# A change to a kernel

A Trainium2 kernel in raw Bass. Each change is traced through the code before it is run; then its result is given, and at the end why.

## The inputs

From the reference program:

~~~python
D_MODEL = 1024
BATCH = 1
SEQ = 256
DEPTH = 2
HEAD_DIM = 64
A_HEADS = 6
A_KV_HEADS = 2
A_GROUP = A_HEADS // A_KV_HEADS
A_WIDTH = A_HEADS * HEAD_DIM
CMP_BLOCK = 32
CMP_STRIDE = 16
SEL_BLOCK = 64
N_SELECT = 16
WINDOW = 512
NSA_Q_BLOCK = 64
FORCE = 1e4
B_HEADS = 4
B_WIDTH = B_HEADS * HEAD_DIM
CONV_K = 4
MLSTM_CHUNK = 64
C_HEADS = 6
C_NOPE = 64
C_ROPE = 32
C_V = 64
C_WIDTH = C_HEADS * C_V
Q_RANK = 192
KV_RANK = 128
ROPE_THETA = 10000.0
ATTN_Q_BLOCK = 128
D_MIX = A_WIDTH + B_WIDTH + C_WIDTH
REL_BUCKETS = 32
REL_MAX_DIST = 128
N_GROUPS = 4
EXPERTS_PER_GROUP = 8
N_EXPERTS = N_GROUPS * EXPERTS_PER_GROUP
TOP_K_INNER = 2
D_EXPERT = 256
EPS = 1e-6
NEG = -1e30
IN_SPLITS = (A_WIDTH, 3 * 2 * A_KV_HEADS * HEAD_DIM, 3 * A_HEADS,
             2 * B_WIDTH, B_WIDTH, 2 * B_HEADS, B_WIDTH,
             Q_RANK, KV_RANK, C_ROPE)
D_IN = 384 + 768 + 18 + 512 + 256 + 8 + 256 + 192 + 128 + 32
kernel_name = 'hybrid_nsa_mlstm_mla_hmoe'
~~~

The reference program's inputs, by name, type and shape:

~~~text
x: float32 [1, 256, 1024]
positions: int32 [1, 256]
rel_bias: float32 [32, 6]
norm1_g: float32 [2, 1024]
w_in: float32 [2, 1024, 2554]
nsa_cmp_pe: float32 [2, 2, 32, 64]
nsa_cmp_w1: float32 [2, 2, 32, 64, 64]
nsa_cmp_w2: float32 [2, 2, 64, 64]
nsa_q_norm: float32 [2, 64]
nsa_k_norm: float32 [2, 64]
nsa_out_norm: float32 [2, 384]
mlstm_conv: float32 [2, 4, 512]
mlstm_i_bias: float32 [2, 4]
mlstm_f_bias: float32 [2, 4]
mlstm_out_norm: float32 [2, 256]
mla_q_a_norm: float32 [2, 192]
mla_w_uq: float32 [2, 192, 576]
mla_kv_a_norm: float32 [2, 128]
mla_w_ukv: float32 [2, 128, 768]
mla_qk_norm: float32 [2, 2, 96]
mla_out_norm: float32 [2, 384]
w_out: float32 [2, 1024, 1024]
norm2_g: float32 [2, 1024]
moe_w_group: float32 [2, 1024, 4]
moe_b_group: float32 [2, 4]
moe_w_expert: float32 [2, 1024, 32]
moe_b_expert: float32 [2, 32]
moe_w_gate: float32 [2, 32, 1024, 256]
moe_w_up: float32 [2, 32, 1024, 256]
moe_w_down: float32 [2, 32, 256, 1024]
~~~

## The kernel

This version passes the check below. Parts that the changes do not touch are left out, as marked.

~~~python
from contextlib import ExitStack
import concourse.bass as bass
from concourse import mybir
ALU = mybir.AluOpType
ACT = mybir.ActivationFunctionType
AX = mybir.AxisListType
F32 = mybir.dt.float32
I32 = mybir.dt.int32
U32 = mybir.dt.uint32
P = 128
D = 1024
KM = D // P
SEQ = 256
CH = SEQ // P
DEPTH = 2
HD = 64
AH, AKV = 6, 2
AG = AH // AKV
AW = AH * HD
BH = 4
BW = BH * HD
CHD = 6
NOPE, ROPE = 64, 32
QK = NOPE + ROPE
QR, KVR = 192, 128
QRC = QR // 2
CMP_L, CMP_S = 32, 16
NCMP = (SEQ - CMP_L) // CMP_S + 1
CONV_K = 4
NG, EPG = 4, 8
NE = NG * EPG
FE = 256
NSLOT = 2 * SEQ
WIN = 128
EPS = 1e-6
NEG = -1e30
LOWEST = -3.0e38
BIASW = 384
C_KV, C_GATE, C_BQK, C_BV = AW, 1152, 1170, 1682
O_BV = C_BV - 512
O_IF, O_O, O_DQ = O_BV + BW, O_BV + BW + 8, O_BV + 2 * BW + 8
O_DKV, O_KR, PROJ = O_DQ + QR, O_DQ + QR + KVR, O_DQ + QR + KVR + ROPE
W_IN_ITEMS = [(0, 512), (512, 1170), (1170, 1682), (1682, 2194), (2194, 2554)]
SLOT = KM * 768
NSLOTS = 3
N_ITEMS = len(W_IN_ITEMS) + 2 + NE
E0 = N_ITEMS - NE
ITEM_DMAS = [1, 1, 3, 1, 1, 1, 1] + [3] * NE
C128 = [("ident", 128), ("flip", 128), ("before", 128), ("causal", 256), ("after", 256), ("iota", 512),
        ("inv_freq", 16), ("row_ok", 1), ("head_block", 6)]
C128_AT = {}
# ... lines 52 to 56 left out
BANK_USES = (
# ... lines 58 to 68 left out
N_GROUPS_ATT = 9
def group_uses():
    uses = []
    for s in range(N_GROUPS_ATT + 2):
        if s < N_GROUPS_ATT:
            uses += [(f"LA{s}", 2 * (s % 2)), (f"LB{s}", 2 * (s % 2) + 1)]
        if 1 <= s <= N_GROUPS_ATT:
            uses += [(f"PA{s - 1}", 4), (f"PB{s - 1}", 5)]
        if s >= 2:
            uses += [(f"O{s - 2}", 6 + s % 2)]
    return uses
# ... lines 80 to 84 left out
PER_BANK = [sum(b == k for _, b in BANK_USES) for k in range(8)]
USE = {}
# ... lines 87 to 89 left out
def landed_at(item):
    s = item % NSLOTS
    return s, 16 * sum(ITEM_DMAS[j] for j in range(s, item + 1, NSLOTS))
LANDED_PER_LAYER = [16 * sum(ITEM_DMAS[s::NSLOTS]) for s in range(NSLOTS)]
def trunk(nc, t, out):
    x_in, positions, rel_bias = t["x"], t["positions"], t["rel_bias"]
    ctx = ExitStack()
    with ctx:
        def sb(name, shape, dt=F32):
            return ctx.enter_context(nc.sbuf_tensor(name, shape, dt))
        waits_passed = ctx.enter_context(nc.semaphore("waits_passed"))
        def settle(eng):
            eng.sem_inc(waits_passed, 1)
        class Signal:
            def __init__(self, name, per, credit=0):
                self.sem = ctx.enter_context(nc.semaphore(name))
                self.per, self.credit = per, credit
            def at(self, lay, k):
                return lay * self.per + (k + self.credit)
# ... lines 109 to 111 left out
        ident = cst[:, 0:128]
        def const(name):
            a, w = C128_AT[name]
            return cst[:, a:a + w]
        ones = sb("ones", [P, P])
# ... lines 117 to 143 left out
        arena = sb("arena", [P, 24200])
        at = [0]
        def carve(*shape, parts=P, start=None):
            n = 1
            for s in shape:
                n *= s
            a = at[0] if start is None else start
            if start is None:
                at[0] = a + n
            v = arena[0:parts, a:a + n]
            if len(shape) == 1:
                return v
            names = "abcde"[:len(shape)]
            kw = {names[i]: shape[i] for i in range(len(shape))}
            return v.rearrange(f"p ({' '.join(names)}) -> p {' '.join(names)}", **kw)
# ... lines 159 to 163 left out
        LP = [carve(768, start=xT_at), carve(768, start=xT_at + 768)]
# ... lines 165 to 188 left out
        PT = [carve(6, P, start=pt_at), carve(6, P, start=pt_at + 768)]
# ... lines 190 to 204 left out
        at[0] = moe_at
        xs = carve(KM, NSLOT + WIN)
        ysT = carve(KM, NSLOT + WIN)
        ys = carve(4, D, start=moe_at)
        S = carve(CH, NSLOT)
        tmpS = carve(NSLOT)
        Cw = carve(CH, NSLOT)
        tmpC = carve(NSLOT)
        cwT = carve(4, SEQ)
        xw = [carve(KM, WIN) for _ in range(3)]
        sg = carve(FE)
        h = carve(FE)
        hT = carve(2, WIN)
        rl = carve(CH, NG + NE)
        pg = carve(CH, 8)
# ... lines 220 to 225 left out
        base = carve(CH, NE)
        cnt = carve(NE)
        offs = carve(NE)
        junk = carve(NE)
        assert max(at[0], arena_att) <= 24200, (at[0], arena_att)
        i8g = sb("i8g", [P, CH, 8], U32)
        i8e = sb("i8e", [P, CH, 8], U32)
        offs_i = sb("offs_i", [1, NE], I32)
        pos_i = sb("pos_i", [P, CH], I32)
        PS = ctx.enter_context(nc.psum_tensor("PS", [P, 8, 512], F32))
        bias_rows = nc.dram_tensor("bias_rows", [AH, 512], F32, kind="Internal").ap()
        filled = [Signal(f"bank{b}_filled", PER_BANK[b]) for b in range(8)]
        evacuated = [Signal(f"bank{b}_evacuated", PER_BANK[b], credit=1) for b in range(8)]
        landed = [ctx.enter_context(nc.semaphore(f"slot{s}_landed")) for s in range(NSLOTS)]
        n_att_dmas, n_moe_dmas = 19, 5
        att_params = ctx.enter_context(nc.semaphore("att_params"))
        moe_params = ctx.enter_context(nc.semaphore("moe_params"))
        setup_dma = ctx.enter_context(nc.semaphore("setup_dma"))
        bias_dma = ctx.enter_context(nc.semaphore("bias_dma"))
        setup_mem = ctx.enter_context(nc.semaphore("setup_mem"))
        pe_setup = ctx.enter_context(nc.semaphore("pe_setup"))
        vec_setup = ctx.enter_context(nc.semaphore("vec_setup"))
        angles_ready = ctx.enter_context(nc.semaphore("angles_ready"))
        act_setup = ctx.enter_context(nc.semaphore("act_setup"))
        vec_step = ctx.enter_context(nc.semaphore("vec_step"))
        act_step = ctx.enter_context(nc.semaphore("act_step"))
        pool_step = ctx.enter_context(nc.semaphore("pool_step"))
        out_dma = ctx.enter_context(nc.semaphore("out_dma"))
# ... lines 254 to 300 left out
        S_ready = Signal("S_ready", 1)
        cw_ready = Signal("cw_ready", 1)
        xs_pad = Signal("xs_pad", 1)
        xw_ready = Signal("xw_ready", NE)
        gu_done = Signal("gu_done", NE, credit=3)
        sg_ready = Signal("sg_ready", NE)
        h_ready = Signal("h_ready", NE, credit=1)
        hT_full = Signal("hT_full", NE)
        hT_ready = Signal("hT_ready", NE, credit=1)
        y_full = Signal("y_full", NE, credit=NE)
        y_stored = Signal("y_stored", NE, credit=1)
        credited = [s for s in [*evacuated, gu_done, h_ready, hT_ready, y_full, y_stored]]
        def is_filled(lay, use):
            b, k = USE[use]
            return filled[b].sem, filled[b].at(lay, k)
        def is_evacuated(lay, use):
            b, k = USE[use]
            return evacuated[b].sem, evacuated[b].at(lay, k)
        def is_free(lay, use):
            b, k = USE[use]
            return evacuated[b].sem, evacuated[b].at(lay, k - 1)
        def bank(use):
            return PS[:, USE[use][0], :]
        def has_landed(lay, item, extra=0):
            s, v = landed_at(item)
            return landed[s], lay * LANDED_PER_LAYER[s] + v + extra
        def w_in_view(item):
            a, b = W_IN_ITEMS[item]
            return ring[:, item % NSLOTS, 0:KM * (b - a)].rearrange("p (m n) -> p m n", m=KM)
        w_cmp1 = ring[:, 2, KM * 512:KM * 512 + 2 * 16 * HD].rearrange("p (s j f) -> p s j f", s=2, j=16)
        def w_out_view(half):
            return ring[:, (5 + half) % NSLOTS, 0:KM * 512].rearrange("p (m n) -> p m n", m=KM)
        def w_gu(s):
            return ring[:, s, 0:KM * 2 * FE].rearrange("p (g m f) -> p g m f", g=2, m=KM)
        def w_dn(s):
            return ring[:, s, KM * 2 * FE:SLOT].rearrange("p (f d) -> p f d", f=2)
        SETUP_LOADS = 6
        PHASE_SETUP = 16 * SETUP_LOADS
        block = ctx.enter_context(nc.Block())
        @block.sync
        def _(sp):
            sp.dma_start(x[:, :, :], x_in.rearrange("b (c p) d -> p (b c) d", c=CH)).then_inc(setup_dma, 16)
            sp.dma_start(cst[:, :], t["c128"]).then_inc(setup_dma, 16)
            sp.dma_start(sel4[:, :], t["c4"]).then_inc(setup_dma, 16)
            sp.dma_start(arena[0:32, 0:AH], rel_bias).then_inc(setup_dma, 16)
            sp.dma_start(arena[0:33, 8:520], t["c33"]).then_inc(setup_dma, 16)
            sp.dma_start(pos_i[:, :], positions.rearrange("b (c p) -> p (b c)", c=CH),
                         allow_slow_non_contiguous=True).then_inc(setup_dma, 16)
            def load_expert(lay, e, s):
                q = lay * NE + e
                sp.dma_start(w_gu(s)[:, 0], t["moe_w_gate"].rearrange("l e (p m) f -> (l e) p m f", m=KM)[q])\
                    .then_inc(landed[s], 16)
                sp.dma_start(w_gu(s)[:, 1], t["moe_w_up"].rearrange("l e (p m) f -> (l e) p m f", m=KM)[q])\
                    .then_inc(landed[s], 16)
                sp.dma_start(w_dn(s), t["moe_w_down"].rearrange("l e (p m) d -> (l e) p m d", m=2)[q])\
                    .then_inc(landed[s], 16)
            with sp.Fori(0, DEPTH) as lay:
                used = [(y_full.sem, y_full.at(lay, -2)), (y_full.sem, y_full.at(lay, -1)),
                        (y_full.sem, y_full.at(lay, 0)),
                        is_filled(lay, "T0c1"), is_filled(lay, "T1b")]
                for i, (a, b) in enumerate(W_IN_ITEMS):
                    sp.wait_ge(*used[i])
                    src = t["w_in"].rearrange("l (p m) n -> l p m n", m=KM)[lay][:, :, a:b]
                    sp.dma_start(w_in_view(i), src).then_inc(landed[i % NSLOTS], 16)
                    if i == 2:
                        src = t["nsa_cmp_w1"].rearrange("l s (j b) d f -> l s (b d) j f", b=2)[lay]
                        for k in range(2):
                            sp.dma_start(w_cmp1[:, k], src[k]).then_inc(landed[2], 16)
                for half in range(2):
                    sp.wait_ge(*is_filled(lay, ["hid", "T3c1"][half]))
                    src = t["w_out"].rearrange("l (p m) n -> l p m n", m=KM)[lay][:, :, 512 * half:512 * half + 512]
                    sp.dma_start(w_out_view(half), src).then_inc(landed[(5 + half) % NSLOTS], 16)
                for e, use in enumerate(["T4c1", "wo10", "wo11"]):
                    sp.wait_ge(*is_filled(lay, use))
                    load_expert(lay, e, (E0 + e) % NSLOTS)
                with sp.Fori(0, 9) as it:
                    for u in range(3):
                        e = it * 3 + (3 + u)
                        sp.wait_ge(y_full.sem, y_full.at(lay, e - 2))
                        load_expert(lay, e, (E0 + 3 + u) % NSLOTS)
                for e in (30, 31):
                    sp.wait_ge(y_full.sem, y_full.at(lay, e - 2))
                    load_expert(lay, e, (E0 + e) % NSLOTS)
            sp.wait_ge(x_new.sem, x_new.at(DEPTH - 1, 1))
            sp.dma_start(out.rearrange("b (c p) d -> p (b c) d", c=CH), x[:, :, :]).then_inc(out_dma, 16)
            sp.wait_ge(out_dma, 16)
        @block.gpsimd
        def _(pool):
            for s in credited:
                pool.sem_inc(s.sem, s.credit)
            n = [0]
            def link(ins):
                n[0] += 1
                ins.then_inc(pool_step, 1)
                pool.wait_ge(pool_step, n[0])
            def att_load(l):
                def go(dst, src):
                    pool.dma_start(dst, src, allow_slow_non_contiguous=True).then_inc(att_params, 16)
                go(g1[:, :], t["norm1_g"].rearrange("l (p m) -> l p m", m=KM)[l])
                go(gq[:, :], t["nsa_q_norm"].unsqueeze(2)[l])
                go(gk[:, :], t["nsa_k_norm"].unsqueeze(2)[l])
                go(rows[0:16, :], t["mlstm_conv"].rearrange("l j (k c) -> l (j k) c", c=P)[l])
# ... lines 403 to 418 left out
            def moe_load(l):
                def go(dst, src):
                    pool.dma_start(dst, src, allow_slow_non_contiguous=True).then_inc(moe_params, 16)
                go(g2[:, :], t["norm2_g"].rearrange("l (p m) -> l p m", m=KM)[l])
                go(w_rout[:, :, 0:NG], t["moe_w_group"].rearrange("l (p m) n -> l p m n", m=KM)[l])
                go(w_rout[:, :, NG:], t["moe_w_expert"].rearrange("l (p m) n -> l p m n", m=KM)[l])
                go(b_rout[:, 0:NG], t["moe_b_group"].unsqueeze(1)[l].broadcast_to([P, NG]))
                go(b_rout[:, NG:], t["moe_b_expert"].unsqueeze(1)[l].broadcast_to([P, NE]))
# ... lines 427 to 438 left out
            with pool.Fori(0, DEPTH) as lay:
# ... lines 440 to 452 left out
                link(pool.memset(xs[:, :, NSLOT:], 0.0))
                pool.memset(ysT[:, :, NSLOT:], 0.0).then_inc(xs_pad.sem, 1)
                pool.wait_ge(w_ready.sem, w_ready.at(lay, 1))
                settle(pool)
                for c in range(CH):
                    link(pool.tensor_scalar(tmpC, const("iota"), st[:, 128 + 2 * c:129 + 2 * c],
                                            st[:, 132 + 2 * c:133 + 2 * c], ALU.is_equal, ALU.mult))
                    link(pool.tensor_scalar(Cw[:, c, :], const("iota"), st[:, 129 + 2 * c:130 + 2 * c],
                                            st[:, 133 + 2 * c:134 + 2 * c], ALU.is_equal, ALU.mult))
# ... lines 462 to 471 left out
        def _(pe):
# ... lines 473 to 482 left out
            with pe.Fori(0, DEPTH) as lay:
                def free(use):
                    pe.wait_ge(*is_free(lay, use))
                def fill(ins, use):
                    ins.then_inc(filled[USE[use][0]].sem, 1)
                def turn_tokens(prefix):
                    for i in range(4):
                        use = f"{prefix}{i}"
                        free(use)
                        for k in range(2):
                            for c in range(CH):
                                a = k * SEQ + c * P
                                m = pe.transpose(bank(use)[:, a:a + P], xn[:, c, 2 * i + k, :], ident)
                        fill(m, use)
# ... lines 497 to 500 left out
                def project(use, item, a, b, c, at0=0):
                    w = w_in_view(item)
                    o = W_IN_ITEMS[item][0]
                    for m in range(KM):
                        ins = pe.matmul(bank(use)[:, at0:at0 + b - a], xT[:, m, c * P:(c + 1) * P],
                                        w[:, m, a - o:b - o], start=(m == 0), stop=(m == KM - 1))
                    return ins
# ... lines 508 to 689 left out
                def operands(g, k):
                    hh = 2 * (g % 3) + k
                    if g < 6:
                        b = g // 3
                        return qT[:, hh, :], kT[:, b, hh // AG, :]
                    return mqT[:, hh, :], mkT[:, hh, :]
                def values(g, k, c):
                    hh = 2 * (g % 3) + k
                    if g < 6:
                        a = C_KV + (g // 3 + 1) * 256 + 128 + (hh // AG) * HD
                        return proj[:, c, a:a + HD]
                    return vC[:, c, hh, :]
# ... lines 702 to 717 left out
                def turn_weights(g):
                    pe.wait_ge(p_exp.sem, p_exp.at(lay, g + 1))
                    free(f"PA{g}")
                    for i in range(4):
                        m = pe.transpose(bank(f"PA{g}")[:, i * P:(i + 1) * P],
                                         LP[g % 2][:, 256 + i * P:256 + (i + 1) * P], ident)
                    fill(m, f"PA{g}")
                    free(f"PB{g}")
                    for i in range(2):
                        m = pe.transpose(bank(f"PB{g}")[:, i * P:(i + 1) * P], LP[g % 2][:, i * P:(i + 1) * P], ident)
                    fill(m, f"PB{g}")
                def weighted(g):
                    pe.wait_ge(*is_evacuated(lay, f"PA{g}"))
                    pe.wait_ge(*is_evacuated(lay, f"PB{g}"))
                    free(f"O{g}")
                    for c in range(CH):
                        for k in range(2):
                            o = bank(f"O{g}")[:, (c * 2 + k) * HD:(c * 2 + k + 1) * HD]
                            for s in range(c + 1):
                                i = 4 + k if c == 0 else 2 * k + s
                                m = pe.matmul(o, PT[g % 2][:, i, :], values(g, k, s), start=(s == 0), stop=(s == c))
                    fill(m, f"O{g}")
# ... lines 740 to 779 left out
                o = bank("rank")
                pe.matmul(o[:, 0:NE], const("before"), ind[:, 0, :], start=True, stop=True)
                pe.matmul(o[:, NE:2 * NE], ones[:, :], ind[:, 0, :], start=True, stop=False)
                pe.matmul(o[:, NE:2 * NE], const("before"), ind[:, 1, :], start=False, stop=True)
                pe.matmul(o[:, 2 * NE:3 * NE], ones[:, :], ind[:, 0, :], start=True, stop=False)
                fill(pe.matmul(o[:, 2 * NE:3 * NE], ones[:, :], ind[:, 1, :], start=False, stop=True), "rank")
                pe.wait_ge(S_ready.sem, S_ready.at(lay, 1))
                for mm in range(KM):
                    free(f"xs{mm}")
                    for c in range(CH):
                        m = pe.matmul(bank(f"xs{mm}"), xn[:, c, mm, :], S[:, c, :], start=(c == 0), stop=(c == 1))
                    fill(m, f"xs{mm}")
                for mm in range(KM):
                    pe.wait_ge(*is_evacuated(lay, f"xs{mm}"))
                def gate_up(e, u, ms):
                    s = (E0 + u) % NSLOTS
                    for m in ms:
                        ins = pe.matmul(PS[:, u % 3, :], xw[u % 3][:, m, :], w_gu(s)[:, :, m, :],
                                        start=(m == 0), stop=(m == KM - 1))
                    return ins
                def turn_h(e):
                    pe.wait_ge(h_ready.sem, h_ready.at(lay, e + 1))
                    pe.wait_ge(hT_ready.sem, hT_ready.at(lay, e))
                    for f in range(2):
                        m = pe.transpose(PS[:, 3, f * P:(f + 1) * P], h[:, f:FE:2], ident)
                    m.then_inc(hT_full.sem, 1)
                def down(e, u):
                    s = (E0 + u) % NSLOTS
                    pe.wait_ge(hT_ready.sem, hT_ready.at(lay, e + 1))
                    pe.wait_ge(y_stored.sem, y_stored.at(lay, e))
                    for mm in range(KM):
                        for f in range(2):
                            m = pe.matmul(PS[:, 4 + mm // 4, (mm % 4) * WIN:(mm % 4 + 1) * WIN],
                                          w_dn(s)[:, f, mm * P:(mm + 1) * P], hT[:, f, :],
                                          start=(f == 0), stop=(f == 1))
                    m.then_inc(y_full.sem, 1)
                def start(e, u, extra):
                    pe.wait_ge(xw_ready.sem, xw_ready.at(lay, e + 1))
                    pe.wait_ge(*has_landed(lay, E0 + u, extra))
                start(0, 0, 0)
                gate_up(0, 0, range(KM)).then_inc(gu_done.sem, 1)
                def step(e, u, extra):
                    start(e, u, extra)
                    gate_up(e, u, range(KM // 2))
                    turn_h(e - 1)
                    gate_up(e, u, range(KM // 2, KM)).then_inc(gu_done.sem, 1)
                    down(e - 1, u + 2)
                with pe.Fori(0, 10) as it:
                    for u in range(3):
                        step(it * 3 + (1 + u), 1 + u, it * 48)
                step(31, 1, 480)
                turn_h(31)
                down(31, 1)
                pe.wait_ge(cw_ready.sem, cw_ready.at(lay, 1))
                for i in range(2):
                    free(f"cw{i}")
                    for k in range(2):
                        for c in range(CH):
                            s = 2 * i + k
                            m = pe.transpose(bank(f"cw{i}")[:, k * SEQ + c * P:k * SEQ + (c + 1) * P],
                                             Cw[:, c, s * P:(s + 1) * P], ident)
                    fill(m, f"cw{i}")
                pe.wait_ge(y_stored.sem, y_stored.at(lay, NE))
                for i in range(8):
                    s, k = i // 2, i % 2
                    free(f"ys{i}")
                    for j in range(4):
                        m = pe.transpose(bank(f"ys{i}")[:, j * P:(j + 1) * P],
                                         ysT[:, 4 * k + j, s * P:(s + 1) * P], ident)
                    fill(m, f"ys{i}")
                for i in range(2):
# ... lines 851 to 862 left out
        def _(act):
# ... lines 864 to 868 left out
            with act.Fori(0, DEPTH) as lay:
                def evac(dst, src, use, last=True, **kw):
                    ins = act.activation(dst, src, ACT.Copy, **kw)
                    if last:
                        ins.then_inc(evacuated[USE[use][0]].sem, 1)
                def full(use):
                    act.wait_ge(*is_filled(lay, use))
                def square_sums(dst, src, to):
                    return act.activation(dst, src, ACT.Square, accum_out=to)
                steps = [0]
                def step(ins):
                    steps[0] += 1
                    ins.then_inc(act_step, 1)
                    act.wait_ge(act_step, steps[0])
                def root(v, width, sig=None):
                    step(act.activation(v, v, ACT.Ln, bias=eps_col[0:v.shape[0], :], scale=1.0 / width))
                    ins = act.activation(v, v, ACT.Exp, scale=-0.5)
                    if sig is not None:
                        ins.then_inc(sig.sem, 1)
# ... lines 888 to 1026 left out
                act.activation(st[:, 140:142], st[:, 138:140], ACT.Exp).then_inc(e2_exp.sem, 1)
                for mm in range(0, KM, 2):
                    full(f"xs{mm}")
                    evac(xs[:, mm, 0:NSLOT], bank(f"xs{mm}"), f"xs{mm}", scale=g2[:, mm:mm + 1])
                for mm in range(KM):
                    act.wait_ge(*is_evacuated(lay, f"xs{mm}"))
                act.wait_ge(xs_pad.sem, xs_pad.at(lay, 1))
                act.wait_ge(offs_ready.sem, offs_ready.at(lay, 1))
                def window(e, u):
                    settle(act)
                    o = act.value_load(offs_i[0:1, bass.ds(e, 1)], min_val=0, max_val=NSLOT)
                    act.wait_ge(gu_done.sem, gu_done.at(lay, e - 2))
                    act.activation(xw[u % 3], xs[:, :, bass.ds(o, WIN)], ACT.Copy).then_inc(xw_ready.sem, 1)
                def silu(e, u):
                    act.wait_ge(gu_done.sem, gu_done.at(lay, e + 1))
                    act.wait_ge(h_ready.sem, h_ready.at(lay, e))
                    act.activation(sg, PS[:, u % 3, 0:FE], ACT.Silu).then_inc(sg_ready.sem, 1)
                    act.wait_ge(hT_full.sem, hT_full.at(lay, e + 1))
                    act.wait_ge(y_full.sem, y_full.at(lay, e))
                    act.activation(hT[:, :, :], PS[:, 3, 0:2 * P].rearrange("p (f n) -> p f n", f=2), ACT.Copy)\
                        .then_inc(hT_ready.sem, 1)
                window(0, 0)
                window(1, 1)
                with act.Fori(0, 10) as it:
                    for u in range(3):
                        silu(it * 3 + u, u)
                        window(it * 3 + (u + 2), u + 2)
                silu(30, 0)
                silu(31, 1)
                full("cw0")
                evac(cwT[:, 0:2, :], bank("cw0").rearrange("p (k n) -> p k n", k=2), "cw0")
                for i in range(0, 8, 2):
# ... lines 1059 to 1061 left out
        def _(dve):
            n = [0]
            def link(ins):
                n[0] += 1
                ins.then_inc(vec_step, 1)
                dve.wait_ge(vec_step, n[0])
            dve.wait_ge(pe_setup, 1)
            dve.wait_ge(setup_dma, PHASE_SETUP)
            dve.tensor_copy(arena[0:AH, 520:1032], PS[0:AH, 0, :]).then_inc(vec_setup, 1)
            TWO_PI = 6.283185307179586
            C1 = 6.28125
            C2 = 0.0019350051879882812
            C3 = TWO_PI - C1 - C2
            MAGIC = 12582912.0
# ... lines 1076 to 1079 left out
            link(dve.tensor_scalar(kk, ang, 1.0 / TWO_PI, MAGIC, ALU.mult, ALU.add))
            link(dve.tensor_scalar(kk, kk, MAGIC, None, ALU.subtract))
            for cc in (C1, C2, C3):
                link(dve.scalar_tensor_tensor(ang, kk, -cc, ang, ALU.mult, ALU.add))
            link(dve.tensor_scalar(ang, ang, 3.1415925, -3.1415925, ALU.min, ALU.max))
            link(dve.tensor_scalar(kk, ang, 0.5, None, ALU.mult))
            dve.sem_inc(angles_ready, 1)
            dve.wait_ge(pe_setup, 2)
            dve.tensor_copy(bias_t[:, :, :], PS[:, 0:AH, 0:BIASW]).then_inc(vec_setup, 1)
            dve.wait_ge(act_setup, 2)
            cosf = cosn[:, :, :].rearrange("p c f -> p (c f)")
# ... lines 1091 to 1093 left out
            dve.sem_inc(x_new.sem, 1)
            def bc(ap, shape):
                return ap.unsqueeze(len(ap.shape)).broadcast_to(shape)
            with dve.Fori(0, DEPTH) as lay:
                dve.sem_clear(vec_step)
                n[0] = 0
                def full(use):
                    dve.wait_ge(*is_filled(lay, use))
                def release(ins, use):
                    ins.then_inc(evacuated[USE[use][0]].sem, 1)
                def normalise_tokens(sig):
                    dve.wait_ge(sig.sem, sig.at(lay, 1))
                    for c in range(CH):
                        dve.tensor_scalar(xn[:, c], x[:, c, :].rearrange("p (q m) -> p m q", m=KM), st[:, c:c + 1], None,
                                          ALU.mult).then_inc(xn_ready.sem, 1)
# ... lines 1109 to 1242 left out
                dve.wait_ge(*is_evacuated(lay, "clog"))
                dve.tensor_tensor(cl, cl, bc(cmx, [P, 2 * AH, NCMP]), ALU.subtract).then_inc(clog_pre.sem, 1)
                dve.wait_ge(f_log.sem, f_log.at(lay, 1))
                link(dve.scalar_tensor_tensor(rowf, rowf, 0.0, rowa, ALU.min, ALU.subtract))
# ... lines 1247 to 1262 left out
                for i in range(2):
                    full(f"mB{i}")
                    src = bank(f"mB{i}").rearrange("p (k n) -> p k n", k=2)
                    dve.tensor_tensor(E1[:, 2 * i:2 * i + 2, :], src,
                                      const("after").unsqueeze(1).broadcast_to([P, 2, SEQ]), ALU.add).then_inc(e_pre.sem, 1)
                for i in range(2):
                    src = bank(f"mB{i}").rearrange("p (k n) -> p k n", k=2)
# ... lines 1270 to 1507 left out
                ins = dve.tensor_tensor(base, bank("rank")[:, 0:2 * NE].rearrange("p (c e) -> p c e", c=CH),
                                        offs.unsqueeze(1).broadcast_to([P, CH, NE]), ALU.add)
                release(ins, "rank")
                dve.wait_ge(*is_evacuated(lay, "rank"))
                for c in range(CH):
                    for k in range(2):
                        link(dve.tensor_tensor_reduce(junk, oh[:, k, c], base[:, c], 1.0, 0.0, ALU.mult, ALU.add,
                                                      st[:, 128 + 2 * c + k:129 + 2 * c + k]))
                dve.sem_inc(w_ready.sem, 1)
                for c in range(CH):
                    link(dve.tensor_scalar(tmpS, iota, st[:, 128 + 2 * c:129 + 2 * c], None, ALU.is_equal))
                    link(dve.scalar_tensor_tensor(S[:, c, :], iota, st[:, 129 + 2 * c:130 + 2 * c], tmpS, ALU.is_equal,
                                                  ALU.add))
                dve.sem_inc(S_ready.sem, 1)
                for mm in range(1, KM, 2):
                    full(f"xs{mm}")
                    release(dve.tensor_scalar(xs[:, mm, 0:NSLOT], bank(f"xs{mm}"), g2[:, mm:mm + 1], None, ALU.mult),
                            f"xs{mm}")
                def gated(e, u):
                    dve.wait_ge(sg_ready.sem, sg_ready.at(lay, e + 1))
                    dve.tensor_tensor(h, sg, PS[:, u % 3, FE:2 * FE], ALU.mult).then_inc(h_ready.sem, 1)
                def store(e):
                    o = dve.value_load(offs_i[0:1, bass.ds(e, 1)], min_val=0, max_val=NSLOT)
                    dve.wait_ge(y_full.sem, y_full.at(lay, e + 1))
                    for i in range(2):
                        ins = dve.tensor_copy(ysT[:, 4 * i:4 * i + 4, bass.ds(o, WIN)],
                                              PS[:, 4 + i, :].rearrange("p (m n) -> p m n", m=4))
                    ins.then_inc(y_stored.sem, 1)
                dve.wait_ge(xs_pad.sem, xs_pad.at(lay, 1))
                gated(0, 0)
                with dve.Fori(0, 10) as it:
                    for u in range(3):
                        e = it * 3 + (1 + u)
                        gated(e, 1 + u)
                        store(it * 3 + u)
                gated(31, 1)
                store(30)
                store(31)
                full("cw1")
                release(dve.tensor_copy(cwT[:, 2:4, :], bank("cw1").rearrange("p (k n) -> p k n", k=2)), "cw1")
                for i in range(1, 8, 2):
# ... lines 1549 to 1556 left out
                dve.wait_ge(*is_evacuated(lay, "fo11"))
                dve.sem_inc(x_new.sem, 1)
_INS = ['x', 'positions', 'rel_bias', 'norm1_g', 'w_in', 'nsa_cmp_pe', 'nsa_cmp_w1', 'nsa_cmp_w2', 'nsa_q_norm',
        'nsa_k_norm', 'nsa_out_norm', 'mlstm_conv', 'mlstm_i_bias', 'mlstm_f_bias', 'mlstm_out_norm', 'mla_q_a_norm',
        'mla_w_uq', 'mla_kv_a_norm', 'mla_w_ukv', 'mla_qk_norm', 'mla_out_norm', 'w_out', 'norm2_g', 'moe_w_group',
        'moe_b_group', 'moe_w_expert', 'moe_b_expert', 'moe_w_gate', 'moe_w_up', 'moe_w_down']
def shape_constants():
    import numpy as np
# ... lines 1565 to 1589 left out
def kernel(**inputs):
# ... lines 1591 to 1598 left out
    for name, a in given.items():
        arrays[f"in_{name}"] = a
        aps[name] = nc.dram_tensor(f"in_{name}", a.shape, _mybir.dt.from_np(a.dtype), kind="ExternalInput").ap()
    out = nc.dram_tensor("out_0", (1, SEQ, D), F32, kind="ExternalOutput").ap()
# ... lines 1603 to 1606 left out
~~~

## The check

Each version is built for the chip and then run in the instruction-level simulator with its race detector on. The run must end, and the outputs must be finite and agree with the reference within bounds. A version can fail by a data race, a semaphore race, a deadlock, NaN or inf, wrong values, a read of memory that it has not written, or a refusal by the build. The simulator fills memory that was never written with NaN and refuses most reads of bytes that still belong to an earlier tile.

## Change 1, to the kernel above

~~~diff
--- before.py
+++ after.py
@@ -31,7 +31,9 @@
 NE = NG * EPG
 FE = 256
 NSLOT = 2 * SEQ
-WIN = 128
+WIN = 64
+NEX = NE - 1
+NJOB = 8
 EPS = 1e-6
 NEG = -1e30
 LOWEST = -3.0e38
@@ -43,9 +45,10 @@
 W_IN_ITEMS = [(0, 512), (512, 1170), (1170, 1682), (1682, 2194), (2194, 2554)]
 SLOT = KM * 768
 NSLOTS = 3
-N_ITEMS = len(W_IN_ITEMS) + 2 + NE
-E0 = N_ITEMS - NE
-ITEM_DMAS = [1, 1, 3, 1, 1, 1, 1] + [3] * NE
+E0 = len(W_IN_ITEMS) + 2
+ITEM_DMAS = [1, 1, 3, 1, 1, 1, 1] + [3] * NEX
+JOB_SLOT = (E0 + NEX) % NSLOTS
+JOB = NEX % 3
 C128 = [("ident", 128), ("flip", 128), ("before", 128), ("causal", 256), ("after", 256), ("iota", 512),
         ("inv_freq", 16), ("row_ok", 1), ("head_block", 6)]
 C128_AT = {}
@@ -212,8 +215,8 @@
         tmpC = carve(NSLOT)
         cwT = carve(4, SEQ)
         xw = [carve(KM, WIN) for _ in range(3)]
-        sg = carve(FE)
-        h = carve(FE)
+        sg = carve(FE // 2)
+        h = carve(FE // 2)
         hT = carve(2, WIN)
         rl = carve(CH, NG + NE)
         pg = carve(CH, 8)
@@ -227,10 +230,18 @@
         cnt = carve(NE)
         offs = carve(NE)
         junk = carve(NE)
+        jx = carve(NE)
+        jlast = carve(NE)
+        jfirst = carve(NE)
+        jM = carve(NJOB, NE)
+        jt = carve(NJOB, NE)
+        jobs = carve(2 * NJOB + 2)
         assert max(at[0], arena_att) <= 24200, (at[0], arena_att)
         i8g = sb("i8g", [P, CH, 8], U32)
         i8e = sb("i8e", [P, CH, 8], U32)
         offs_i = sb("offs_i", [1, NE], I32)
+        jobs_i = sb("jobs_i", [1, 2 * NJOB + 2], I32)
+        jobs_before = sb("jobs_before", [1, 1])
         pos_i = sb("pos_i", [P, CH], I32)
         PS = ctx.enter_context(nc.psum_tensor("PS", [P, 8, 512], F32))
         bias_rows = nc.dram_tensor("bias_rows", [AH, 512], F32, kind="Internal").ap()
@@ -301,15 +312,21 @@
         S_ready = Signal("S_ready", 1)
         cw_ready = Signal("cw_ready", 1)
         xs_pad = Signal("xs_pad", 1)
-        xw_ready = Signal("xw_ready", NE)
-        gu_done = Signal("gu_done", NE, credit=3)
-        sg_ready = Signal("sg_ready", NE)
-        h_ready = Signal("h_ready", NE, credit=1)
-        hT_full = Signal("hT_full", NE)
-        hT_ready = Signal("hT_ready", NE, credit=1)
-        y_full = Signal("y_full", NE, credit=NE)
-        y_stored = Signal("y_stored", NE, credit=1)
-        credited = [s for s in [*evacuated, gu_done, h_ready, hT_ready, y_full, y_stored]]
+        xw_ready = Signal("xw_ready", NEX)
+        gu_done = Signal("gu_done", NEX, credit=3)
+        sg_ready = Signal("sg_ready", NEX)
+        h_ready = Signal("h_ready", NEX, credit=1)
+        hT_full = Signal("hT_full", NEX)
+        hT_ready = Signal("hT_ready", NEX, credit=1)
+        y_full = Signal("y_full", NEX, credit=2)
+        y_stored = Signal("y_stored", NEX, credit=3)
+        jobs_made = Signal("jobs_made", 1)
+        slot_left = Signal("slot_left", 1, credit=1)
+        job = {n: Signal(f"job_{n}", 0, credit=c) for n, c in
+               (("gu_landed", 0), ("dn_landed", 0), ("xw_ready", 0), ("gu_done", 1), ("sg_ready", 0), ("h_ready", 1),
+                ("hT_full", 0), ("hT_ready", 0), ("y_full", 1), ("y_stored", 1))}
+        credited = [*evacuated, gu_done, h_ready, hT_ready, y_full, y_stored, slot_left, job["gu_done"], job["h_ready"],
+                    job["y_full"], job["y_stored"]]
         def is_filled(lay, use):
             b, k = USE[use]
             return filled[b].sem, filled[b].at(lay, k)
@@ -324,6 +341,13 @@
         def has_landed(lay, item, extra=0):
             s, v = landed_at(item)
             return landed[s], lay * LANDED_PER_LAYER[s] + v + extra
+        def job_counts(eng):
+            return (eng.value_load(jobs_i[0:1, 2 * NJOB:2 * NJOB + 1], min_val=1, max_val=NJOB),
+                    eng.value_load(jobs_i[0:1, 2 * NJOB + 1:2 * NJOB + 2], min_val=0, max_val=NJOB * DEPTH))
+        def job_entry(eng, column, it, most):
+            return eng.value_load(jobs_i[0:1, bass.ds(it + column * NJOB, 1)], min_val=0, max_val=most)
+        def wait_job(eng, name, g, unit=1):
+            eng.wait_ge(job[name].sem, g * unit + job[name].credit)
         def w_in_view(item):
             a, b = W_IN_ITEMS[item]
             return ring[:, item % NSLOTS, 0:KM * (b - a)].rearrange("p (m n) -> p m n", m=KM)
@@ -352,11 +376,11 @@
                     .then_inc(landed[s], 16)
                 sp.dma_start(w_gu(s)[:, 1], t["moe_w_up"].rearrange("l e (p m) f -> (l e) p m f", m=KM)[q])\
                     .then_inc(landed[s], 16)
-                sp.dma_start(w_dn(s), t["moe_w_down"].rearrange("l e (p m) d -> (l e) p m d", m=2)[q])\
+                sp.dma_start(w_dn(s), t["moe_w_down"].rearrange("l e (m p) d -> (l e) p m d", m=2)[q])\
                     .then_inc(landed[s], 16)
             with sp.Fori(0, DEPTH) as lay:
-                used = [(y_full.sem, y_full.at(lay, -2)), (y_full.sem, y_full.at(lay, -1)),
-                        (y_full.sem, y_full.at(lay, 0)),
+                used = [(y_full.sem, y_full.at(lay, -1)), (y_full.sem, y_full.at(lay, 0)),
+                        (slot_left.sem, slot_left.at(lay, 0)),
                         is_filled(lay, "T0c1"), is_filled(lay, "T1b")]
                 for i, (a, b) in enumerate(W_IN_ITEMS):
                     sp.wait_ge(*used[i])
@@ -378,9 +402,21 @@
                         e = it * 3 + (3 + u)
                         sp.wait_ge(y_full.sem, y_full.at(lay, e - 2))
                         load_expert(lay, e, (E0 + 3 + u) % NSLOTS)
-                for e in (30, 31):
-                    sp.wait_ge(y_full.sem, y_full.at(lay, e - 2))
-                    load_expert(lay, e, (E0 + e) % NSLOTS)
+                sp.wait_ge(y_full.sem, y_full.at(lay, NEX - 3))
+                load_expert(lay, NEX - 1, (E0 + NEX - 1) % NSLOTS)
+                sp.wait_ge(jobs_made.sem, jobs_made.at(lay, 1))
+                sp.wait_ge(y_full.sem, y_full.at(lay, NEX - 2))
+                settle(sp)
+                n_jobs, before = job_counts(sp)
+                with sp.Fori(0, n_jobs) as it:
+                    q = lay * NE + job_entry(sp, 1, it, NE - 1)
+                    wait_job(sp, "gu_done", before + it)
+                    for k, name in enumerate(("moe_w_gate", "moe_w_up")):
+                        sp.dma_start(w_gu(JOB_SLOT)[:, k], t[name].rearrange("l e (p m) f -> (l e) p m f", m=KM)[q])\
+                            .then_inc(job["gu_landed"].sem, 16)
+                    wait_job(sp, "y_full", before + it)
+                    sp.dma_start(w_dn(JOB_SLOT), t["moe_w_down"].rearrange("l e (m p) d -> (l e) p m d", m=2)[q])\
+                        .then_inc(job["dn_landed"].sem, 16)
             sp.wait_ge(x_new.sem, x_new.at(DEPTH - 1, 1))
             sp.dma_start(out.rearrange("b (c p) d -> p (b c) d", c=CH), x[:, :, :]).then_inc(out_dma, 16)
             sp.wait_ge(out_dma, 16)
@@ -791,45 +827,60 @@
                     fill(m, f"xs{mm}")
                 for mm in range(KM):
                     pe.wait_ge(*is_evacuated(lay, f"xs{mm}"))
-                def gate_up(e, u, ms):
-                    s = (E0 + u) % NSLOTS
+                def gate_up(u, s, ms):
                     for m in ms:
-                        ins = pe.matmul(PS[:, u % 3, :], xw[u % 3][:, m, :], w_gu(s)[:, :, m, :],
-                                        start=(m == 0), stop=(m == KM - 1))
+                        for k in range(2):
+                            ins = pe.matmul(PS[k * WIN:(k + 1) * WIN, u % 3, 0:FE], xw[u % 3][:, m, :],
+                                            w_gu(s)[:, :, m, k * P:(k + 1) * P], start=(m == 0), stop=(m == KM - 1))
                     return ins
-                def turn_h(e):
-                    pe.wait_ge(h_ready.sem, h_ready.at(lay, e + 1))
-                    pe.wait_ge(hT_ready.sem, hT_ready.at(lay, e))
-                    for f in range(2):
-                        m = pe.transpose(PS[:, 3, f * P:(f + 1) * P], h[:, f:FE:2], ident)
-                    m.then_inc(hT_full.sem, 1)
-                def down(e, u):
-                    s = (E0 + u) % NSLOTS
-                    pe.wait_ge(hT_ready.sem, hT_ready.at(lay, e + 1))
-                    pe.wait_ge(y_stored.sem, y_stored.at(lay, e))
+                def turn_h():
+                    return pe.transpose(PS[:, 3, 0:P], h, ident)
+                def down(u, s):
                     for mm in range(KM):
                         for f in range(2):
-                            m = pe.matmul(PS[:, 4 + mm // 4, (mm % 4) * WIN:(mm % 4 + 1) * WIN],
-                                          w_dn(s)[:, f, mm * P:(mm + 1) * P], hT[:, f, :],
-                                          start=(f == 0), stop=(f == 1))
-                    m.then_inc(y_full.sem, 1)
+                            ins = pe.matmul(PS[:, 4 + u % 3, mm * WIN:(mm + 1) * WIN], w_dn(s)[:, f, mm * P:(mm + 1) * P],
+                                            hT[:, f, :], start=(f == 0), stop=(f == 1))
+                    return ins
                 def start(e, u, extra):
                     pe.wait_ge(xw_ready.sem, xw_ready.at(lay, e + 1))
                     pe.wait_ge(*has_landed(lay, E0 + u, extra))
+                def finish_turn(e):
+                    pe.wait_ge(h_ready.sem, h_ready.at(lay, e + 1))
+                    pe.wait_ge(hT_ready.sem, hT_ready.at(lay, e))
+                    turn_h().then_inc(hT_full.sem, 1)
+                def finish_down(e, u):
+                    pe.wait_ge(hT_ready.sem, hT_ready.at(lay, e + 1))
+                    pe.wait_ge(y_stored.sem, y_stored.at(lay, e - 2))
+                    down(u, (E0 + u) % NSLOTS).then_inc(y_full.sem, 1)
                 start(0, 0, 0)
-                gate_up(0, 0, range(KM)).then_inc(gu_done.sem, 1)
-                def step(e, u, extra):
-                    start(e, u, extra)
-                    gate_up(e, u, range(KM // 2))
-                    turn_h(e - 1)
-                    gate_up(e, u, range(KM // 2, KM)).then_inc(gu_done.sem, 1)
-                    down(e - 1, u + 2)
-                with pe.Fori(0, 10) as it:
+                gate_up(0, E0 % NSLOTS, range(KM)).then_inc(gu_done.sem, 1)
+                with pe.Fori(0, NEX // 3) as it:
                     for u in range(3):
-                        step(it * 3 + (1 + u), 1 + u, it * 48)
-                step(31, 1, 480)
-                turn_h(31)
-                down(31, 1)
+                        e = it * 3 + (1 + u)
+                        s = (E0 + 1 + u) % NSLOTS
+                        start(e, 1 + u, it * 48)
+                        gate_up(1 + u, s, range(KM // 2))
+                        finish_turn(it * 3 + u)
+                        gate_up(1 + u, s, range(KM // 2, KM)).then_inc(gu_done.sem, 1)
+                        finish_down(it * 3 + u, u)
+                finish_turn(NEX - 1)
+                finish_down(NEX - 1, (NEX - 1) % 3)
+                pe.wait_ge(jobs_made.sem, jobs_made.at(lay, 1))
+                pe.wait_ge(y_stored.sem, y_stored.at(lay, NEX - 2))
+                pe.wait_ge(hT_ready.sem, hT_ready.at(lay, NEX))
+                settle(pe)
+                n_jobs, before = job_counts(pe)
+                with pe.Fori(0, n_jobs) as it:
+                    g = before + it
+                    wait_job(pe, "xw_ready", g + 1)
+                    wait_job(pe, "gu_landed", g + 1, 32)
+                    gate_up(JOB, JOB_SLOT, range(KM)).then_inc(job["gu_done"].sem, 1)
+                    wait_job(pe, "h_ready", g + 1)
+                    turn_h().then_inc(job["hT_full"].sem, 1)
+                    wait_job(pe, "hT_ready", g + 1)
+                    wait_job(pe, "dn_landed", g + 1, 16)
+                    wait_job(pe, "y_stored", g)
+                    down(JOB, JOB_SLOT).then_inc(job["y_full"].sem, 1)
                 pe.wait_ge(cw_ready.sem, cw_ready.at(lay, 1))
                 for i in range(2):
                     free(f"cw{i}")
@@ -839,7 +890,9 @@
                             m = pe.transpose(bank(f"cw{i}")[:, k * SEQ + c * P:k * SEQ + (c + 1) * P],
                                              Cw[:, c, s * P:(s + 1) * P], ident)
                     fill(m, f"cw{i}")
-                pe.wait_ge(y_stored.sem, y_stored.at(lay, NE))
+                pe.wait_ge(y_stored.sem, y_stored.at(lay, NEX))
+                wait_job(pe, "y_stored", before + n_jobs)
+                pe.sem_inc(slot_left.sem, 1)
                 for i in range(8):
                     s, k = i // 2, i % 2
                     free(f"ys{i}")
@@ -1032,27 +1085,48 @@
                     act.wait_ge(*is_evacuated(lay, f"xs{mm}"))
                 act.wait_ge(xs_pad.sem, xs_pad.at(lay, 1))
                 act.wait_ge(offs_ready.sem, offs_ready.at(lay, 1))
+                def silu(u):
+                    return act.activation(sg, PS[:, u % 3, 0:P], ACT.Silu)
+                def copy_hT():
+                    return act.activation(hT[:, :, :], PS[:, 3, 0:P].rearrange("p (f n) -> p f n", f=2), ACT.Copy)
                 def window(e, u):
                     settle(act)
                     o = act.value_load(offs_i[0:1, bass.ds(e, 1)], min_val=0, max_val=NSLOT)
                     act.wait_ge(gu_done.sem, gu_done.at(lay, e - 2))
                     act.activation(xw[u % 3], xs[:, :, bass.ds(o, WIN)], ACT.Copy).then_inc(xw_ready.sem, 1)
-                def silu(e, u):
+                def gate(e, u):
                     act.wait_ge(gu_done.sem, gu_done.at(lay, e + 1))
                     act.wait_ge(h_ready.sem, h_ready.at(lay, e))
-                    act.activation(sg, PS[:, u % 3, 0:FE], ACT.Silu).then_inc(sg_ready.sem, 1)
+                    silu(u).then_inc(sg_ready.sem, 1)
                     act.wait_ge(hT_full.sem, hT_full.at(lay, e + 1))
                     act.wait_ge(y_full.sem, y_full.at(lay, e))
-                    act.activation(hT[:, :, :], PS[:, 3, 0:2 * P].rearrange("p (f n) -> p f n", f=2), ACT.Copy)\
-                        .then_inc(hT_ready.sem, 1)
+                    copy_hT().then_inc(hT_ready.sem, 1)
                 window(0, 0)
                 window(1, 1)
-                with act.Fori(0, 10) as it:
+                with act.Fori(0, NEX // 3 - 1) as it:
                     for u in range(3):
-                        silu(it * 3 + u, u)
+                        gate(it * 3 + u, u)
                         window(it * 3 + (u + 2), u + 2)
-                silu(30, 0)
-                silu(31, 1)
+                for e in range(NEX - 4, NEX):
+                    gate(e, e)
+                    if e + 2 < NEX:
+                        window(e + 2, e + 2)
+                act.wait_ge(jobs_made.sem, jobs_made.at(lay, 1))
+                act.wait_ge(h_ready.sem, h_ready.at(lay, NEX))
+                act.wait_ge(y_full.sem, y_full.at(lay, NEX))
+                settle(act)
+                n_jobs, before = job_counts(act)
+                with act.Fori(0, n_jobs) as it:
+                    g = before + it
+                    o = job_entry(act, 0, it, NSLOT)
+                    wait_job(act, "gu_done", g)
+                    act.activation(xw[JOB], xs[:, :, bass.ds(o, WIN)], ACT.Copy).then_inc(job["xw_ready"].sem, 1)
+                    wait_job(act, "gu_done", g + 1)
+                    wait_job(act, "h_ready", g)
+                    silu(JOB).then_inc(job["sg_ready"].sem, 1)
+                    wait_job(act, "hT_full", g + 1)
+                    wait_job(act, "y_full", g)
+                    copy_hT().then_inc(job["hT_ready"].sem, 1)
                 full("cw0")
                 evac(cwT[:, 0:2, :], bank("cw0").rearrange("p (k n) -> p k n", k=2), "cw0")
                 for i in range(0, 8, 2):
@@ -1065,6 +1139,7 @@
                 n[0] += 1
                 ins.then_inc(vec_step, 1)
                 dve.wait_ge(vec_step, n[0])
+            dve.memset(jobs_before[:, :], 0.0)
             dve.wait_ge(pe_setup, 1)
             dve.wait_ge(setup_dma, PHASE_SETUP)
             dve.tensor_copy(arena[0:AH, 520:1032], PS[0:AH, 0, :]).then_inc(vec_setup, 1)
@@ -1523,26 +1598,60 @@
                     full(f"xs{mm}")
                     release(dve.tensor_scalar(xs[:, mm, 0:NSLOT], bank(f"xs{mm}"), g2[:, mm:mm + 1], None, ALU.mult),
                             f"xs{mm}")
+                link(dve.tensor_scalar(jx, cnt, float(WIN), None, ALU.is_gt))
+                for k in range(2, SEQ // WIN):
+                    link(dve.scalar_tensor_tensor(jx, cnt, float(k * WIN), jx, ALU.is_gt, ALU.add))
+                link(dve.tensor_tensor_scan(jlast, ones[:, 0:NE], jx, 1.0, ALU.mult, ALU.add))
+                link(dve.tensor_tensor(jfirst, jlast, jx, ALU.subtract))
+                place = bc(iota[:, 0:NJOB], [P, NJOB, NE])
+                def by_expert(v):
+                    return v.unsqueeze(1).broadcast_to([P, NJOB, NE])
+                link(dve.tensor_tensor(jM, place, by_expert(jfirst), ALU.is_ge))
+                link(dve.tensor_tensor(jt, place, by_expert(jlast), ALU.is_lt))
+                link(dve.tensor_tensor(jM, jM, jt, ALU.mult))
+                link(dve.tensor_tensor(jt, place, by_expert(jfirst), ALU.subtract))
+                link(dve.tensor_scalar(jt, jt, 1.0, float(WIN), ALU.add, ALU.mult))
+                link(dve.tensor_scalar(jx, cnt, float(WIN), None, ALU.subtract))
+                link(dve.tensor_tensor(jt, jt, by_expert(jx), ALU.min))
+                link(dve.tensor_tensor(jt, jt, by_expert(offs), ALU.add))
+                link(dve.tensor_tensor(jt, jt, jM, ALU.mult))
+                link(dve.tensor_reduce(jobs[:, 0:NJOB], jt, AX.X, ALU.add))
+                link(dve.tensor_tensor(jt, jM, by_expert(iota[:, 0:NE]), ALU.mult))
+                link(dve.tensor_reduce(jobs[:, NJOB:2 * NJOB], jt, AX.X, ALU.add))
+                link(dve.tensor_copy(jobs[:, 0:1], offs[:, NE - 1:NE]))
+                link(dve.memset(jobs[:, NJOB:NJOB + 1], float(NE - 1)))
+                link(dve.tensor_copy(jobs[:, 2 * NJOB:2 * NJOB + 1], jlast[:, NE - 1:NE]))
+                link(dve.tensor_copy(jobs[0:1, 2 * NJOB + 1:], jobs_before[:, :]))
+                link(dve.tensor_tensor(jobs_before[:, :], jobs_before[:, :], jobs[0:1, 2 * NJOB:2 * NJOB + 1], ALU.add))
+                link(dve.tensor_copy(jobs_i[0:1, :], jobs[0:1, :]))
+                dve.sem_inc(jobs_made.sem, 1)
+                def gate_times_up(u):
+                    return dve.tensor_tensor(h, sg, PS[:, u % 3, P:2 * P], ALU.mult)
+                def store(o, u):
+                    return dve.tensor_copy(ysT[:, :, bass.ds(o, WIN)],
+                                           PS[:, 4 + u % 3, :].rearrange("p (m n) -> p m n", m=KM))
                 def gated(e, u):
                     dve.wait_ge(sg_ready.sem, sg_ready.at(lay, e + 1))
-                    dve.tensor_tensor(h, sg, PS[:, u % 3, FE:2 * FE], ALU.mult).then_inc(h_ready.sem, 1)
-                def store(e):
+                    gate_times_up(u).then_inc(h_ready.sem, 1)
+                def stored(e, u):
                     o = dve.value_load(offs_i[0:1, bass.ds(e, 1)], min_val=0, max_val=NSLOT)
                     dve.wait_ge(y_full.sem, y_full.at(lay, e + 1))
-                    for i in range(2):
-                        ins = dve.tensor_copy(ysT[:, 4 * i:4 * i + 4, bass.ds(o, WIN)],
-                                              PS[:, 4 + i, :].rearrange("p (m n) -> p m n", m=4))
-                    ins.then_inc(y_stored.sem, 1)
+                    store(o, u).then_inc(y_stored.sem, 1)
                 dve.wait_ge(xs_pad.sem, xs_pad.at(lay, 1))
                 gated(0, 0)
-                with dve.Fori(0, 10) as it:
+                with dve.Fori(0, NEX // 3) as it:
                     for u in range(3):
-                        e = it * 3 + (1 + u)
-                        gated(e, 1 + u)
-                        store(it * 3 + u)
-                gated(31, 1)
-                store(30)
-                store(31)
+                        gated(it * 3 + (1 + u), 1 + u)
+                        stored(it * 3 + u, u)
+                stored(NEX - 1, NEX - 1)
+                n_jobs, before = job_counts(dve)
+                with dve.Fori(0, n_jobs) as it:
+                    g = before + it
+                    o = job_entry(dve, 0, it, NSLOT)
+                    wait_job(dve, "sg_ready", g + 1)
+                    gate_times_up(JOB).then_inc(job["h_ready"].sem, 1)
+                    wait_job(dve, "y_full", g + 1)
+                    store(o, JOB).then_inc(job["y_stored"].sem, 1)
                 full("cw1")
                 release(dve.tensor_copy(cwT[:, 2:4, :], bank("cw1").rearrange("p (k n) -> p k n", k=2)), "cw1")
                 for i in range(1, 8, 2):
~~~

### Trace

1. The hunks in order.
- Constants: `WIN` 128 to 64, `NEX`=31, `NJOB`=8, `E0`=7, `JOB_SLOT`=38%3=2, `JOB`=31%3=1; `ITEM_DMAS` covers 31 experts.
- Arena: `sg`, `h` are halved; `jx, jlast, jfirst, jM, jt, jobs` are new; `jobs_i`, `jobs_before` are separate tensors.
- Signals: per `NEX`, new credits, `jobs_made`, `slot_left`, ten `job` signals; helpers `job_counts`, `job_entry`, `wait_job`.
- SP: `w_dn` row order, `used`, expert 30, a run-time job loop.
- PE: two column tiles in banks 0-2, one transpose into bank 3, `down` into banks 4-6, job loop, `slot_left`.
- ACT: `gate`/`window` schedule, job loop.
- DVE: `jobs_before` memset, job table, `gated`/`stored`, job loop.

2. Space. `xs` and `ysT` lose 512 words each, `xw` 1536, `sg`+`h` 256, `hT` 128: 2944 released. Added are 96+512+18=626. `ys` takes 4096 words at `moe_at`; `xs` now takes 8*576=4608, so `ys` stays short of `ysT`. Space shrinks.

3. Gate/up layout. `PS[k*WIN:(k+1)*WIN, u%3, 0:FE]` gets 64 tokens on partitions 0-63 or 64-127, with 2*128 columns: gate in 0:128, up in 128:256. Do the two open groups clear each other's bits? The Trainium skill's PSUM page gives the cleared region as the bank times the quadrants written. k=0 covers quadrants 0-1 and k=1 quadrants 2-3, so each sum survives. Start partition 64 is a permitted column tile.

4. Down layout. `h` is [128,128], rows (k,n). Its transpose gives `PS[f, k*64+n]`, and `rearrange("p (f n)")` makes `hT[p,f,n]` feature f*128+p. `w_down` with `(m p) d -> p m d` holds row f*128+p at `[p,f]`, so the orders agree. Eight outputs of 64 fill 512 columns, one bank; each mm group closes before the next opens.

5. Job table. `jx` counts cnt>64, >128, >192. The scan from 1.0 leaves `jlast` = 1 + running sum, and `jfirst = jlast - jx`. Can it exceed eight? An extra window needs at least 65 of 512 rows, so at most 7 extras plus job 0: 8. Job 0 lies below every `jfirst`, so its masked sums are 0, then replaced by `offs[31]` and 31. Job p of an expert starts at `offs + min((p-jfirst+1)*64, cnt-64)`. For cnt=150, jx=2: starts 64 and min(128,86)=86, covering 64-149.

6. Do garbage tails survive in `ysT`? Static windows run in rising e, so a tail past an expert is overwritten by the following experts' windows, and expert 31 goes in job 0. Extra windows lie wholly inside their expert. `offs[31]` at most 512, plus 64, is 576, the width of `xs` and `ysT`. Every one of the 512 rows is written; the pads are memset.

7. Initialisation. All 18 words of `jobs[0:1]` are written: 0:8 and 8:16 by reductions, 16 from `jlast`, 17 from `jobs_before`. `jobs_before` is memset at DVE's start without its own increment. Is the later read ordered? Many later DVE instructions increment `vec_step` and are waited for; DVE is strict FIFO by the skill's TensorE page, and the first read lies after those `link` waits.

8. Static loop counts. PE gates 0, then 10*3 gives 1..30; turn/down 0..29, then 30. ACT: windows 0,1, nine trips give gates 0..26 and windows 2..28; the tail gives gates 27..30 and windows 29,30. DVE: gated 0..30, stored 0..29, then 30. PE's turn of e needs `xw_ready` of e+1 first; ACT issues window(e+1) before gate(e), also at e=29. No cycle appears.

9. Static semaphores. `y_stored.at(e-2)` is e+1 with credit 3: store e-3 finished, the previous user of bank 4+e%3. `gu_done.at(e-2)` is e+1: gate_up e-3 finished, so `xw` is free. `y_full` credit 2: `at(e-2)` means down e-3 done, freeing the slot. `h` is rewritten only after `sg_ready`, which follows the previous `hT_full`.

10. Job entry. Slot 2 was last held by e=28; SP waits `y_full.at(lay, 29)`, down 28 done. Bank 5 was last used by e=28; `y_stored.at(29)`=32 means 29 stores, 28 included. Bank 3 is free by `hT_ready.at(31)`, bank 1 by `finish_turn(28)`'s `h_ready`. ACT waits for all `h_ready` and `y_full`, so `sg`, `hT`, `xw[1]` are free.

11. Job trips. g=0: SP passes gu_done>=1 and y_full>=1 by credit. PE waits gu_landed>=32, h_ready>=2, hT_ready>=1, dn_landed>=16, y_stored>=1. At g=1 SP needs gu_done>=2, so the next two gate/up DMAs start only after job 0's were consumed; each full count identifies its job. ACT and DVE counts follow likewise. In layer 1 `before` equals layer 0's jobs, matching semaphores that are never cleared; job signals have `per`=0. At the last trip PE waits y_stored >= before+n_jobs+1.

12. Leaving. `cw0` is filled before the final `y_stored` wait, and bank 6 is newly used. If `cw` lies there (its bank is left out), is store 29 finished? At least one job runs, and its `h_ready` comes from a DVE instruction after `stored(30)`. FIFO execution puts store 29 earlier, and PE has waited for it.

13. Next layer. Items 0 and 1 need y_full 32 and 33: downs 29 and 30. Item 2 needs `slot_left`>=2, raised after all job stores. In layer 0 the thresholds 1, 2, 1 come from credits. `jobs_i` is rewritten only after layer 1's weights passed through SP, PE and ACT, so older loads are done. `settle` stands between waits and first loads on SP, PE and ACT; DVE's loads follow its own linked copy.

14. Weighing. Bank assignments and the code producing `cnt` and `iota` are partly left out; no verdict rests on them. No printed line leaves an access unordered or a value wrong. The riskiest new access is the DMA into slot 2 for jobs, closed by `wait_job(sp, "gu_done", before + it)` and `y_full.at(lay, NEX - 2)`. The forecast is a pass.

Verdict before the run: it passes the check (chance of passing: 86 in 100).

### Result

The version failed with a data race.

~~~text
RaceCondition: Single-core race (core 0)
WRITE(arena) without proper synchronization with prior op WRITE(arena) which is DVE instruction #370, but this WRITE is only synchronized with DVE instructions through #369.
Prior Instruction I-3465 : DVE TensorCopy out=[dt.float32@arena_set:R[DVE_tmp_3470][[24200, 128], [576, 8], [1, 64]]] in=[dt.float32@PS_set+2048:[[4096, 128], [1, 512]]]  update:S[y_stored]++1
Current Instruction I-3494 : DVE TensorCopy out=[dt.float32@arena_set:R[DVE_tmp_3499][[24200, 128], [576, 8], [1, 64]]] in=[dt.float32@PS_set+2560:[[4096, 128], [1, 512]]]  update:S[y_stored]++1
~~~

## Trying a fix

The message names two DVE copies of 64-column windows into `ysT`: I-3465 (#370) from bank 4, `PS_set+2048`, and I-3494 from bank 5, `+2560`. These are `store` calls of consecutive experts e-1 and e, whose windows overlap when an expert has fewer than 64 rows. Before store e, DVE waits only for down e. That proves the `gated(e)` multiply, #369, issued just before store e-1. The old `y_stored.at(lay, e)` made down e follow store e-1; the changed `finish_down` waits for `y_stored.at(lay, e - 2)`, proving only store e-3. The later copy must wait for store e-1. Waiting in `stored` keeps the three banks; restoring PE's threshold would undo their overlap. Job stores are covered: PE waits for job `y_stored`, and job 0's `h_ready` follows `stored(30)`.

~~~diff
--- before.py
+++ after.py
@@ -1637,4 +1637,5 @@
                     o = dve.value_load(offs_i[0:1, bass.ds(e, 1)], min_val=0, max_val=NSLOT)
                     dve.wait_ge(y_full.sem, y_full.at(lay, e + 1))
+                    dve.wait_ge(y_stored.sem, y_stored.at(lay, e))
                     store(o, u).then_inc(y_stored.sem, 1)
                 dve.wait_ge(xs_pad.sem, xs_pad.at(lay, 1))
~~~

With credit 3, `y_stored.at(lay, e)` is reached once e stores of the layer have finished, so store e follows store e-1. Expert 0 passes on the credit, or on layer 0's 31 stores in layer 1. The wait names only earlier DVE work, so it adds no cycle. No space is added. A second fault in the job loop, unreached so far, is the main risk. Chance of passing: 81 in 100.

The patched version passed the check.

The pass confirms that a wait for the previous static store closes the reported race and that no second fault shows in the job loop; the patched version was not run on a chip. The patch cures the fault: PE keeps its three-bank rotation, and DVE gives up issuing a static store before the last one has completed. The forecast's "names only earlier DVE work" is false for expert 0 in layer 0, where Pool's credit of 3 meets the wait.

## Why change 1 failed

In the check, program order on DVE does not order two writes to the same bytes. That rule comes from the message; the check accepts the later write only behind a wait that covers the earlier one, directly or through other engines, or behind an explicit drain. It decides the case because the tail of one window must lose to the next window's rows.

Before the change the order came through PE: its threshold for reusing the banks happened to cover the previous store as well, so `y_full` carried both facts to DVE. Harm on a chip is unsettled: the Trainium skill's VectorE page denies that DRAIN is a data-visibility fence, but what it measures is stale reads, not a write after a write.

The trace in hindsight. Step 6 went wrong: "a tail past an expert is overwritten by the following experts' windows" names the overlap and assumes the order of the writes. Step 9 then worked out that `y_stored.at(e-2)` means only "store e-3 finished", and used it for the bank alone. Store e-2 is covered another way, since it is issued before gated e, whose `h` down e needs. Store e-1 has no such cover. The removed `y_stored.at(lay, e)` was printed in the diff.

Step 12's "FIFO execution puts store 29 earlier" is a different argument and holds in the message's accounting: a wait for a later DVE compute instruction covers those before it. The first job's `h_ready` comes from an instruction after stores 29 and 30, and that job's `y_full` follows it, so its store is ordered behind both. Step 7's closure for `jobs_before` holds in the same way, and the patched version leaves that memset as it was. Step 14's "No printed line leaves an access unordered" falls with step 6.

Step 5's bound of seven extra windows holds, though a second extra window of one expert needs only 64 more rows, not 65. Step 11's counts hold, but it misplaces one wait: PE's wait for `before+n_jobs+1` stands after the loop and the `cw` transposes, while the last trip itself waits for `before+n_jobs`. PE's `wait_job(pe, "y_stored", g)` already chains job stores to each other, so the patched version needs no wait inside that loop.

To carry over. When a deeper PSUM rotation relaxes a producer's wait on a store semaphore, check whether that wait also ordered the stores' destinations, above all where run-time windows overlap and the last writer must win.
